# Transformer layer: gated convolution, latent attention, routed experts, final normalisation

A Trainium2 kernel in raw Bass, and a series of changes to it. Each change is traced through the code, then its result is given.

The kernel runs as a chain of blocks: input normalisation and gated projection, depthwise convolution with query and key projections, attention, merge, routing, experts and the final normalisation. Inside a block the sync, Pool, scalar, vector and tensor engines run their own streams, and counted semaphores order every hand-over; SBUF buffers opened in a block are given back at its end and reused by the next. In `expert_block` the value `m`, read from `n_blocks`, sets the number of 128-row blocks to `m + 2`: Pool gathers token rows, sync streams weights through a ring of four slots, and the scalar stream stores each result block to `y_dram`. `final_block` gathers two rows of `y_dram` per token through `dest`, adds them to the scaled `h1`, normalises and writes the output.

## The inputs

The reference program's inputs, by name, type and shape:

~~~text
x: float32 [1, 1024, 1024]
meta_tokens: float32 [16, 1024]
ln_in_g: float32 [1024]
ln_in_b: float32 [1024]
w_in: float32 [1, 1024, 1696]
conv_w: float32 [1, 31, 512]
conv_b: float32 [1, 512]
conv_ln_g: float32 [1, 512]
conv_ln_b: float32 [1, 512]
q_norm_g: float32 [1, 384]
w_uq: float32 [1, 384, 768]
kv_norm_g: float32 [1, 256]
w_ukv: float32 [1, 256, 1024]
conv_out_g: float32 [1, 512]
attn_out_g: float32 [1, 512]
w_o: float32 [1, 1024, 1024]
ln1_g: float32 [1, 1024]
ln1_b: float32 [1, 1024]
w_rg: float32 [1, 1024, 4]
b_rg: float32 [1, 4]
w_re: float32 [1, 1024, 32]
b_re: float32 [1, 32]
w_gate: float32 [1, 32, 1024, 256]
w_up: float32 [1, 32, 1024, 256]
w_down: float32 [1, 32, 256, 1024]
ln2_g: float32 [1, 1024]
ln2_b: float32 [1, 1024]
~~~

## The kernel

This version passes the check below. Parts that the changes do not touch are left out, as marked.

~~~python
import concourse.bass as bass
from concourse import mybir
from contextlib import ExitStack
import numpy as np
F32 = mybir.dt.float32
I32 = mybir.dt.int32
ALU = mybir.AluOpType
ACT = mybir.ActivationFunctionType
AX = mybir.AxisListType
P = 128
D = 1024
T = 1024
NT = T // P
META = 16
KD = D // P
C = 512
NC4 = C // P
TAPS = 31
CHUNK = 64
H = 8
NOPE, ROPE, VD = 64, 32, 64
QK = NOPE + ROPE
QL, KVL = 384, 256
ZR = QL + KVL + ROPE
G, EG, E = 4, 8, 32
F = 256
MAXB = E + 2 * T // P - 1
ALPHA = float(np.float32(2.0 ** 0.25))
EPS = 1e-5
PAD = TAPS - 1 - META
UW = PAD + META + T
WGU, WDN = KD * 2 * F, (F // P) * D
WE = WGU + WDN
RING = 4
K_ID = 0
K_TRI = K_ID + P
K_ONE = K_TRI + P
K_COS = K_ONE + P
K_SIN = K_COS + (NT + 1) * ROPE
K_IOTA = K_SIN + (NT + 1) * ROPE
K_MASK = K_IOTA + P
K_NEG = K_MASK + P
K_TOK = K_NEG + CHUNK
K_DESC = K_TOK + NT
K_MH = K_DESC + EG
K_EPS = K_MH + NT
K_END = K_EPS + 1
# ... lines 48 to 69 left out
    def __init__(self, engine, semaphore):
        self.engine, self.semaphore, self.count = engine, semaphore, 0
# ... lines 72 to 74 left out
        self.engine.wait_ge(self.semaphore, self.count)
def inverse_root(pool, chain, const, out, var, scale):
    r, n = out.shape
    chain(pool.tensor_scalar(out, var, scale, EPS, ALU.mult, ALU.add))
    return pool.tensor_tensor(out, out, const[:r, K_MH:K_MH + n], ALU.pow)
def rows(t):
    return META if t == 0 else P
def col(t):
    return 0 if t == 0 else META + P * (t - 1)
def input_block(nc, a, ps, const, hT, u, h_dram, y_dram):
    ctx = ExitStack()
    with ctx:
        sb = lambda n, s, d=F32: ctx.enter_context(nc.sbuf_tensor(n, s, d))
        sem = lambda n: ctx.enter_context(nc.semaphore(n))
        x_t = sb("x_t", [P, 2, D])
        h_t = sb("h_t", [P, 2, D])
        g_in = sb("g_in", [P, D])
        b_in = sb("b_in", [P, D])
        w_c = sb("w_c", [P, NC4, KD * 2 * P])
        sg = sb("sg", [P, 2, 512])
        stats = sb("stats", [P, 2, 12])
        mv = sb("mv", [P, 2, 2])
        rstd = sb("rstd", [P, 2, 1])
        zeros = sb("zeros", [P, D])
        ident = const[:, K_ID:K_ID + P]
        consts_in, w_in = sem("a_consts_in"), [sem(f"a_w_in{c}") for c in range(NC4)]
        x_in = [sem("a_x_in0"), sem("a_x_in1")]
        stats_done, rstd_done, normed, scaled, h_done = (sem("a_" + n) for n in ("stats", "rstd", "normed", "scaled", "h"))
        h_out = [sem("a_h_out0"), sem("a_h_out1")]
        transposed, hT_act, hT_dve = (sem("a_" + n) for n in ("transposed", "hT_act", "hT_dve"))
        gate_done, sig_done, u_done, link = (sem("a_" + n) for n in ("gate", "sig", "u", "link"))
        zeroed, plink, zeros_out = sem("a_zeroed"), sem("a_plink"), sem("a_zeros_out")
        block = ctx.enter_context(nc.Block())
        units = [(0, 0)] + [(n, c) for n in range(2) for c in range(NC4)]
        @block.sync
        def _(sp):
            sp.dma_start(const[:, :], a["consts"]).then_inc(consts_in, 16)
            for t in range(NT + 1):
                if t >= 2:
                    sp.wait_ge(normed, t - 1)
                src = a["meta_tokens"] if t == 0 else a["x"][0, P * (t - 1):P * t, :]
                sp.dma_start(x_t[:rows(t), t % 2, :], src).then_inc(x_in[t % 2], 16)
                if t == 0:
                    sp.dma_start(g_in[:, :], a["ln_in_g"].rearrange("(a n) -> a n", a=1).broadcast_to([P, D])).then_inc(consts_in, 16)
                    sp.dma_start(b_in[:, :], a["ln_in_b"].rearrange("(a n) -> a n", a=1).broadcast_to([P, D])).then_inc(consts_in, 16)
                if t >= 2:
                    sp.wait_ge(h_done, t - 1)
                    if t >= 3:
                        sp.dma_start(h_dram[P * (t - 3):P * (t - 2), :], h_t[:, t % 2, :]).then_inc(h_out[t % 2], 16)
            for t in (NT - 1, NT):
                sp.wait_ge(h_done, t + 1)
                sp.dma_start(h_dram[P * (t - 1):P * t, :], h_t[:, t % 2, :]).then_inc(h_out[t % 2], 16)
            sp.wait_ge(h_out[0], 16 * (NT // 2))
            sp.wait_ge(h_out[1], 16 * (NT // 2))
        @block.gpsimd
        def _(pool):
            chain = Chain(pool, plink)
            pool.memset(u[:, :, 0:PAD], 0.0).then_inc(zeroed, 1)
            pool.memset(zeros[:, :], 0.0).then_inc(zeroed, 1)
            pool.wait_ge(consts_in, 48)
            for t in range(NT + 1):
                r = rows(t)
                pool.wait_ge(stats_done, t + 1)
                inverse_root(pool, chain, const, rstd[:r, t % 2, :], mv[:r, t % 2, 1:2], 1.0).then_inc(rstd_done, 1)
                pool.wait_ge(scaled, t + 1)
                pool.tensor_tensor(h_t[:r, t % 2, :], h_t[:r, t % 2, :], b_in[:r, :], ALU.add).then_inc(h_done, 1)
        def take(eng, ns, t, half, done):
            r = rows(t)
# ... lines 143 to 150 left out
        def _(dve):
            chain = Chain(dve, link)
            def gated(j):
                n, c = units[j]
                dve.wait_ge(sig_done, j + 1)
                if j == 0:
                    nc.vector.tensor_tensor(u[:, :, PAD:PAD + META], ps[:, 2, 0:64].rearrange("p (c t) -> p c t", t=META),
                                            sg[:, 0, 0:64].rearrange("p (c t) -> p c t", t=META), ALU.mult).then_inc(u_done, 1)
                else:
                    at = PAD + META + 512 * n
# ... lines 161 to 180 left out
                if t >= 1:
                    take(dve, nc.vector, t - 1, 1, hT_dve)
            take(dve, nc.vector, NT, 1, hT_dve)
            for j in range(len(units)):
                gated(j)
        @block.scalar
        def _(act):
            for c in range(NC4):
                act.dma_start(w_c[:, c, :], a["w_conv_in"][:, c, :]).then_inc(w_in[c], 16)
            act.wait_ge(zeroed, 2)
            act.dma_start(y_dram[E * P:MAXB * P, :].rearrange("(b p) d -> p b d", p=P),
                          zeros[:, :].unsqueeze(1).broadcast_to([P, MAXB - E, D])).then_inc(zeros_out, 16)
            for t in range(NT + 1):
                take(act, nc.scalar, t, 0, hT_act)
            for j in range(len(units)):
                act.wait_ge(gate_done, j + 1)
                if j >= 2:
                    act.wait_ge(u_done, j - 1)
                src, dst = (ps[:, 3, 0:64], sg[:, 0, 0:64]) if j == 0 else (ps[:, 3 + 2 * (j % 2), :], sg[:, j % 2, :])
                nc.scalar.activation(dst, src, ACT.Sigmoid).then_inc(sig_done, 1)
            act.wait_ge(zeros_out, 16)
        @block.tensor
        def _(pe):
            pe.wait_ge(consts_in, 48)
            for t in range(NT + 1):
                r = rows(t)
                pe.wait_ge(h_done, t + 1)
                if t >= 1:
                    pe.wait_ge(hT_act, t)
                    pe.wait_ge(hT_dve, t)
                for k in range(KD):
                    last = nc.tensor.transpose(ps[:, k // 4, (k % 4) * P:(k % 4) * P + r], h_t[:r, t % 2, k * P:(k + 1) * P],
                                               ident[:r, :r])
                last.then_inc(transposed, 1)
            pe.wait_ge(hT_act, NT + 1)
            pe.wait_ge(hT_dve, NT + 1)
            for j, (n, c) in enumerate(units):
                if j >= 2:
                    pe.wait_ge(u_done, j - 1)
                    pe.wait_ge(sig_done, j - 1)
                if j == 0:
                    for c0 in range(NC4):
                        pe.wait_ge(w_in[c0], 16)
                        for part in range(2):
                            for k in range(KD):
                                w = w_c[:, c0, k * 2 * P + part * P:k * 2 * P + (part + 1) * P]
                                last = nc.tensor.matmul(ps[:, 2 + part, c0 * META:(c0 + 1) * META], w, hT[:, k, 0:META],
                                                        start=(k == 0), stop=(k == KD - 1))
                else:
                    at = META + 512 * n
                    for part in range(2):
                        for k in range(KD):
                            w = w_c[:, c, k * 2 * P + part * P:k * 2 * P + (part + 1) * P]
                            last = nc.tensor.matmul(ps[:, 2 + 2 * (j % 2) + part, :], w, hT[:, k, at:at + 512],
                                                    start=(k == 0), stop=(k == KD - 1))
                last.then_inc(gate_done, 1)
def tap(nc, chain, u, acc, cw, c, k):
    if k == 0:
        chain(nc.vector.tensor_scalar(acc[:, c, :], u[:, c, 0:T], cw[:, c, 0:1], cw[:, c, TAPS:TAPS + 1], ALU.mult, ALU.add))
    else:
        chain(nc.vector.scalar_tensor_tensor(acc[:, c, :], u[:, c, k:k + T], cw[:, c, k:k + 1], acc[:, c, :], ALU.mult, ALU.add))
def mixer_block(nc, a, ps, const, hT, u, acc, cw, qT, kT, v_all, v_meta, z, zT, q_t, k_t):
    ctx = ExitStack()
    with ctx:
        sb = lambda n, s, d=F32: ctx.enter_context(nc.sbuf_tensor(n, s, d))
        sem = lambda n: ctx.enter_context(nc.semaphore(n))
        w_z = sb("w_z", [P, KD, ZR])
        w_q = sb("w_q", [P, 3, H * QK])
        w_kv = acc[:, 2:4, :]
        qg = sb("qg", [P, 5])
        ssq = sb("ssq", [P, 2, 2])
        rr = sb("rr", [P, 2, 2])
        ra = sb("ra", [P, H, ROPE])
        rb = sb("rb", [P, H, ROPE])
        ka = sb("ka", [P, ROPE])
        kb = sb("kb", [P, ROPE])
        ident = const[:, K_ID:K_ID + P]
        w_ready, wz_ready, vm_in = sem("b_w"), sem("b_wz"), sem("b_vm")
        folded, z_mm, z_sq, z_copied, z_cp2, r_done = (sem("b_" + n) for n in ("folded", "z", "z_sq", "z_cp", "z_cp2", "r"))
        zT_mm, zT_a, zT_d = (sem("b_" + n) for n in ("zT_mm", "zT_a", "zT_d"))
        q_mm, kv_mm, q_ev, k_ev, v_ev, roped = (sem("b_" + n) for n in ("q_mm", "kv_mm", "q_ev", "k_ev", "v_ev", "roped"))
        tq_mm, tk_mm, tq_ev, tk_ev, pl, vl = (sem("b_" + n) for n in ("tq_mm", "tk_mm", "tq_ev", "tk_ev", "pl", "vl"))
        block = ctx.enter_context(nc.Block())
        NS = NT + 1
        @block.sync
        def _(sp):
            sp.dma_start(w_z[:, :, :], a["w_z"]).then_inc(wz_ready, 16)
            sp.dma_start(w_q[:, :, :], a["w_q"]).then_inc(w_ready, 16)
            sp.dma_start(w_kv[:, :, :], a["w_kv"]).then_inc(w_ready, 16)
            sp.dma_start(qg[:, :], a["qkv_g"]).then_inc(w_ready, 16)
            sp.dma_start(cw[:, :, :], a["conv_wb"]).then_inc(w_ready, 16)
            for h in range(H):
                if h == 0:
                    sp.wait_ge(v_ev, 1)
                    sp.wait_ge(folded, 6)
                sp.dma_start(v_meta[META * h:META * (h + 1), VD * h:VD * (h + 1)],
                             v_all[:META, 0, VD * h:VD * (h + 1)]).then_inc(vm_in, 16)
            sp.wait_ge(vm_in, 16 * H)
        @block.gpsimd
        def _(pool):
# ... lines 281 to 283 left out
            for k in range(2):
                pool.tensor_scalar(w_kv[:, k, :], w_kv[:, k, :], qg[:, 3 + k:4 + k], None, ALU.mult).then_inc(folded, 1)
            pool.memset(v_meta[:, :], 0.0).then_inc(folded, 1)
            chain = Chain(pool, pl)
            for t in range(NS):
# ... lines 289 to 304 left out
                pool.tensor_tensor(k_t[:r, :, NOPE:NOPE + half], one(ka, 0), one(kb, half), ALU.subtract)
                pool.tensor_tensor(k_t[:r, :, NOPE + half:QK], one(kb, 0), one(ka, half), ALU.add).then_inc(roped, 1)
                if t >= 1:
                    pool.wait_ge(q_ev, 2 * t)
# ... lines 309 to 312 left out
                    pool.tensor_tensor(q_t[:r, :, NOPE:NOPE + half], ra[:r, :, 0:half], rb[:r, :, half:ROPE], ALU.subtract)
                    pool.tensor_tensor(q_t[:r, :, NOPE + half:QK], rb[:r, :, 0:half], ra[:r, :, half:ROPE], ALU.add).then_inc(roped, 1)
        @block.scalar
        def _(act):
            for t in range(NS + 1):
                if t < NS:
                    r = rows(t)
                    act.wait_ge(z_mm, t + 1)
                    if t:
                        act.wait_ge(zT_mm, t)
                        act.wait_ge(roped, 1 if t == 1 else 2 * t - 2)
                        nc.scalar.activation(z[:r, 0:QL], ps[:r, 0, 0:QL], ACT.Copy).then_inc(z_copied, 1)
                        act.wait_ge(z_copied, t)
                        nc.scalar.activation(ps[:r, 0, 0:QL], ps[:r, 0, 0:QL], ACT.Square, accum_out=ssq[:r, t % 2, 0:1])
                    nc.scalar.activation(z[:r, QL:ZR], ps[:r, 1, 0:KVL + ROPE], ACT.Copy).then_inc(z_cp2, 1)
                    act.wait_ge(z_cp2, t + 1)
                    nc.scalar.activation(ps[:r, 1, 0:KVL], ps[:r, 1, 0:KVL], ACT.Square, accum_out=ssq[:r, t % 2, 1:2]).then_inc(z_sq, 1)
                if t >= 1:
                    e = t - 1
                    r = rows(e)
                    act.wait_ge(r_done, e + 1)
                    if e:
                        act.wait_ge(q_mm, e)
                        if e >= 2:
                            act.wait_ge(tq_mm, e - 1)
                        for b in range(2):
                            nc.scalar.activation(q_t[:r, 4 * b:4 * b + 4, :].rearrange("p h d -> p (h d)"), ps[:r, 4 + b, 0:4 * QK],
                                                 ACT.Copy, scale=rr[:r, e % 2, 0:1]).then_inc(q_ev, 1)
                    act.wait_ge(kv_mm, e + 1)
                    if e:
                        act.wait_ge(tk_mm, e)
                    nc.scalar.activation(k_t[:r, :, 0:NOPE], ps[:r, 6, :].rearrange("p (h d) -> p h d", d=NOPE), ACT.Copy,
                                         scale=rr[:r, e % 2, 1:2]).then_inc(k_ev, 1)
                    nc.scalar.activation(v_all[:r, e, :], ps[:r, 7, :], ACT.Copy, scale=rr[:r, e % 2, 1:2]).then_inc(v_ev, 1)
        taps = [(c, k) for c in range(2) for k in range(TAPS)]
        @block.vector
        def _(dve):
            done = 0
            dve.wait_ge(w_ready, 64)
            dve.wait_ge(wz_ready, 16)
            chain = Chain(dve, vl)
            for t in range(NS + 1):
                if t < NS:
                    r = rows(t)
                    dve.wait_ge(zT_mm, t + 1)
                    if t >= 1:
                        dve.wait_ge(kv_mm, t)
                    if t:
                        nc.vector.tensor_copy(zT[:, 0:3, 0:r], ps[:, 2, 0:3 * P].rearrange("p (k t) -> p k t", t=P)[:, :, 0:r]).then_inc(zT_d, 1)
                    nc.vector.tensor_copy(zT[:, 3:5, 0:r], ps[:, 3, 0:2 * P].rearrange("p (k t) -> p k t", t=P)[:, :, 0:r]).then_inc(zT_a, 1)
                if t >= 1 and t <= NS:
                    e = t - 1
                    r = rows(e)
                    if e:
                        dve.wait_ge(tq_mm, e)
                        for b in range(2):
                            nc.vector.tensor_copy(qT[:, 4 * b:4 * b + 4, P * (e - 1):P * e],
                                                  ps[:QK, 2 + b, :].rearrange("p (h t) -> p h t", t=P)).then_inc(tq_ev, 1)
                    dve.wait_ge(tk_mm, e + 1)
                    for b in range(2):
                        nc.vector.tensor_copy(kT[:, 4 * b:4 * b + 4, col(e):col(e) + r],
                                              ps[:QK, 6 + b, :].rearrange("p (h t) -> p h t", t=P)[:, :, 0:r]).then_inc(tk_ev, 1)
                upto = len(taps) * (t + 1) // (NS + 1)
                while done < upto:
                    tap(nc, chain, u, acc, cw, *taps[done])
                    done += 1
# ... lines 379 to 443 left out
def attention_block(nc, ps, const, u, acc, cw, qT, kT, v_all, v_meta, o_all, p, pT):
    ctx = ExitStack()
    with ctx:
        sb = lambda n, s, d=F32: ctx.enter_context(nc.sbuf_tensor(n, s, d))
        sem = lambda n: ctx.enter_context(nc.semaphore(n))
# ... lines 449 to 460 left out
        NU = len(units)
# ... lines 462 to 465 left out
        def dve_evacs(n):
            return sum(i >= 4 for i, _ in units[:n])
# ... lines 468 to 530 left out
        def _(act):
            for n, (i, h) in enumerate(units):
                if h == 0:
                    act.wait_ge(m_mm, i + 1)
                    if i >= 1:
                        act.wait_ge(m_arg, i)
                    nc.scalar.activation(m_s[:, :, :], ps[:, 7, 0:P].rearrange("p (h k) -> p h k", k=META), ACT.Copy).then_inc(m_copied, 1)
                    if i >= 2:
                        act.wait_ge(o_done, i - 1)
                act.wait_ge(biased, n + 1)
                if n >= 2:
                    act.wait_ge(t_mm, n - 1)
                keys = P * (i + 1)
                src = ps[:, 2 * (n % 2):2 * (n % 2) + 2, :].rearrange("p b n -> p (b n)")[:, 0:keys]
                nc.scalar.activation(p[:, n % 2, 0:keys], src, ACT.Exp, bias=bias[:, h:h + 1], scale=scale,
                                     accum_out=sums[:, i % 2, h:h + 1]).then_inc(exp_done, 1)
                if h == H - 1:
                    act.wait_ge(m_arg, i + 1)
                    nc.scalar.activation(m_p[:, :, :], m_p[:, :, :], ACT.Exp).then_inc(m_exp, 1)
                act.wait_ge(t_mm, n + 1)
                if n >= 2:
                    act.wait_ge(pv_mm, n - 1)
                m = min(4, i + 1)
                nc.scalar.activation(pT[:, n % 2, 0:m, :].rearrange("p k t -> p (k t)"), ps[:, 4, 0:m * P], ACT.Copy).then_inc(ev_act, 1)
                if h == 0 and i >= 1:
                    act.wait_ge(m_t, i)
                    nc.scalar.activation(m_pT[:, :], ps[:, 7, 0:P], ACT.Copy).then_inc(m_tc, 1)
            act.wait_ge(m_t, NT)
            nc.scalar.activation(m_pT[:, :], ps[:, 7, 0:P], ACT.Copy).then_inc(m_tc, 1)
# ... lines 560 to 609 left out
def merge_block(nc, a, ps, const, acc, o_all, h_dram, h1, h1_dram, logits):
    ctx = ExitStack()
    with ctx:
        sb = lambda n, s, d=F32: ctx.enter_context(nc.sbuf_tensor(n, s, d))
        sem = lambda n: ctx.enter_context(nc.semaphore(n))
# ... lines 615 to 642 left out
        def _(sp):
            sp.dma_start(cg[:, :, :], a["conv_ln"]).then_inc(w_in, 16)
            sp.dma_start(g_o[:, :], a["out_g"]).then_inc(w_in, 16)
            sp.dma_start(w_o[:, :, :], a["w_o"]).then_inc(w_in, 16)
            sp.dma_start(w_r[:, :, :], a["w_r"]).then_inc(w_in, 16)
            sp.dma_start(g1[:, :], a["ln1_g"].broadcast_to([P, D])).then_inc(w_in, 16)
            sp.dma_start(b1[:, :], a["ln1_b"].broadcast_to([P, D])).then_inc(w_in, 16)
            for t in range(NT):
                if t >= 1:
                    sp.wait_ge(y_done, 2 * t)
                sp.dma_start(res[:, :], h_dram[P * t:P * (t + 1), :]).then_inc(h_in, 16)
                if t >= 1:
                    sp.wait_ge(h1_done, t)
                    if t >= 2:
                        sp.wait_ge(h1_out, 16 * (t - 1))
                    sp.dma_start(h1_dram[P * (t - 1):P * t, :], h1[:, t - 1, :]).then_inc(h1_out, 16)
            sp.wait_ge(h1_done, NT)
            sp.wait_ge(h1_out, 16 * (NT - 1))
            sp.dma_start(h1_dram[P * (NT - 1):P * NT, :], h1[:, NT - 1, :]).then_inc(h1_out, 16)
            sp.wait_ge(h1_out, 16 * NT)
        @block.gpsimd
        def _(pool):
            chain = Chain(pool, plink)
            pool.wait_ge(w_in, 96)
            for k in range(KD):
                pool.tensor_scalar(w_o[:, k, :], w_o[:, k, :], g_o[:, k:k + 1], None, ALU.mult).then_inc(wo_folded, 1)
            pool.wait_ge(rc_ev, 2)
            inverse_root(pool, chain, const, rc[:, :], rc[:, :], 1.0 / C).then_inc(rc_done, 1)
            pool.wait_ge(o_sq, NT)
            inverse_root(pool, chain, const, ra[:, :], ra[:, :], 1.0 / C).then_inc(rc_done, 1)
            for t in range(NT):
                pool.wait_ge(h_in, 16 * (t + 1))
                pool.tensor_scalar(res[:, :], res[:, :], ALPHA, None, ALU.mult).then_inc(res_done, 1)
                pool.wait_ge(stats_done, t + 1)
                inverse_root(pool, chain, const, rstd[:, :], mv[:, 1:2], 1.0).then_inc(rstd_done, 1)
                pool.wait_ge(gained, t + 1)
                pool.tensor_tensor(h1[:, t, :], h1[:, t, :], b1[:, :], ALU.add).then_inc(h1_done, 1)
        @block.vector
        def _(dve):
            chain = Chain(dve, link)
            for n in range(2):
                at = slice(512 * n, 512 * (n + 1))
                dve.wait_ge(sum_mm, n + 1)
                for c in range(NC4):
                    nc.vector.scalar_tensor_tensor(acc[:, c, at], ps[:, n, :], -1.0 / C, acc[:, c, at], ALU.mult, ALU.add).then_inc(centred, 1)
            for n in range(2):
                at = slice(512 * n, 512 * (n + 1))
# ... lines 690 to 692 left out
                for c in range(NC4):
                    dve.wait_ge(centred, NC4 * n + c + 1)
                    nc.vector.tensor_tensor(acc[:, c, at], acc[:, c, at], rs[:, n, :], ALU.mult).then_inc(scaled, 1)
                dve.wait_ge(csum_mm, n + 1)
                nc.vector.tensor_copy(rc[:, 4 * n:4 * n + 4], ps[:, 4, 4 * n:4 * n + 4]).then_inc(rc_ev, 1)
            for t in range(NT + 1):
                if t < NT:
# ... lines 700 to 716 left out
                    dve.wait_ge(rstd_done, t + 1)
                    nc.vector.tensor_scalar(h1[:, t, :], y_t[:, :], mv[:, 0:1], rstd[:, :], ALU.subtract, ALU.mult).then_inc(normed, 1)
                    dve.wait_ge(normed, t + 1)
                    nc.vector.tensor_tensor(h1[:, t, :], h1[:, t, :], g1[:, :], ALU.mult).then_inc(gained, 1)
                if t >= 1:
                    dve.wait_ge(hT_mm, t)
# ... lines 723 to 725 left out
                    dve.wait_ge(lg_mm, t)
                    nc.vector.tensor_copy(logits[:, t - 1, :], ps[:, 7, 0:G + E]).then_inc(lg_ev, 1)
        @block.scalar
        def _(act):
            act.wait_ge(w_in, 96)
            for n in range(2):
                at = slice(512 * n, 512 * (n + 1))
                for c in range(NC4):
                    act.wait_ge(centred, NC4 * n + c + 1)
                    if n:
                        act.wait_ge(var_mm, n)
                    nc.scalar.activation(sq[:, c, :], acc[:, c, at], ACT.Square).then_inc(squared, 1)
                act.wait_ge(var_mm, n + 1)
                nc.scalar.activation(rs[:, n, :], ps[:, 2 + n, :], ACT.Sqrt, scale=1.0 / C,
                                     bias=const[:, K_EPS:K_EPS + 1]).then_inc(var_ev, 1)
            for t in range(NT):
                if t >= NC4:
                    act.wait_ge(o_sq, t - 3)
                nc.scalar.activation(sq[:, t % NC4, :], o_all[:, t, :], ACT.Square, accum_out=ra[:, t:t + 1]).then_inc(o_sq, 1)
            for n in range(2):
                at = slice(512 * n, 512 * (n + 1))
                for c in range(NC4):
                    act.wait_ge(scaled, NC4 * n + c + 1)
                    nc.scalar.activation(acc[:, c, at], acc[:, c, at], ACT.Silu, scale=cg[:, 0, c:c + 1], bias=cg[:, 1, c:c + 1]).then_inc(silu, 1)
                for c in range(NC4):
                    act.wait_ge(silu, NC4 * n + c + 1)
                    if n:
                        act.wait_ge(csum_mm, n)
                    if n == 0 and c == 0:
                        act.wait_ge(o_sq, NT)
                    nc.scalar.activation(sq[:, c, :], acc[:, c, at], ACT.Square).then_inc(c_sq, 1)
            for t in range(NT + 1):
                if t < NT:
                    act.wait_ge(oT_mm, t + 1)
                    if t >= 1:
                        act.wait_ge(ya_mm, t)
                    nc.scalar.activation(oT[:, :, :].rearrange("p k t -> p (k t)"), ps[:, 4, :], ACT.Copy).then_inc(oT_ev, 1)
                if t >= 1:
                    act.wait_ge(hT_mm, t)
                    if t >= 2:
                        act.wait_ge(lg_mm, t - 1)
                    nc.scalar.activation(hT1[:, 0:4, :].rearrange("p k t -> p (k t)"), ps[:, 5, :], ACT.Copy).then_inc(hT_a, 1)
# ... lines 768 to 830 left out
def route_block(nc, a, ps, const, logits, comb, dest, token_of, expert_of, n_blocks):
    ctx = ExitStack()
    with ctx:
        sb = lambda n, s, d=F32: ctx.enter_context(nc.sbuf_tensor(n, s, d))
        sem = lambda n: ctx.enter_context(nc.semaphore(n))
# ... lines 836 to 847 left out
        A = sb("A", [P, 2, NT, G, EG])
        M = sb("M", [P, NT, E])
# ... lines 850 to 870 left out
        def _(sp):
            sp.dma_start(rb[:, :], a["b_r"].broadcast_to([P, G + E])).then_inc(bias_in, 16)
            sp.wait_ge(bias_in, 16)
        @block.scalar
        def _(act):
            act.wait_ge(args, 2)
            nc.scalar.activation(expo[:, :, :], expo[:, :, :], ACT.Exp).then_inc(exps, 1)
        @block.tensor
        def _(pe):
            pe.wait_ge(mset, 1)
            flat = M[:, :, :].rearrange("p t e -> p (t e)")
            nc.tensor.matmul(ps[:, 0, 0:NT * E], const[:, K_TRI:K_TRI + P], flat, start=True, stop=True)
            nc.tensor.matmul(ps[:, 1, 0:NT * E], const[:, K_ONE:K_ONE + P], flat, start=True, stop=True).then_inc(counted, 1)
            for n in range(2 * NT):
                pe.wait_ge(made, n + 1)
                last = nc.tensor.matmul(ps[:, 2, 0:MAXB + 1], sel[:, n % 2, :], blk[:, n % 2, :], start=(n == 0), stop=(n == 2 * NT - 1))
                last.then_inc(used, 1)
        @block.vector
        def _(dve):
# ... lines 890 to 956 left out
            for n in range(2 * NT):
                j, t = n // NT, n % NT
                if n >= 2:
                    dve.wait_ge(used, n - 1)
                v.tensor_scalar(sel[:, n % 2, :], io(P), pp[:, j, t:t + 1], None, ALU.is_equal)
                v.tensor_scalar(blk[:, n % 2, :], io(MAXB + 1), bb[:, j, t:t + 1], const[:, K_TOK + t:K_TOK + t + 1],
                                ALU.is_equal, ALU.mult).then_inc(made, 1)
            chain(v.tensor_copy(of1[0:1, 0:E], const[0:1, K_IOTA:K_IOTA + E]))
            tt(of[0:1, :, :], incl[0:1, :].unsqueeze(1).broadcast_to([1, 16, E]),
               const[0:1, K_IOTA:K_IOTA + 16].unsqueeze(2).broadcast_to([1, 16, E]), ALU.is_le)
            chain(v.reduce_sum(of1[0:1, E:E + 16], of[0:1, :, :], AX.X))
            chain(v.tensor_scalar(expert_of[0:1, :], of1[0:1, :], float(E - 1), None, ALU.min))
            chain(v.tensor_scalar(n_blocks[0:1, 0:1], incl[0:1, E - 1:E], float(E - 2), None, ALU.add))
            dve.wait_ge(used, 2 * NT)
            chain(v.tensor_copy(token_of[:, :], ps[:, 2, 0:MAXB + 1]))
def expert_block(nc, a, ps, const, h1_dram, y_dram, token_of, expert_of, n_blocks):
    ctx = ExitStack()
    with ctx:
        sb = lambda n, s, d=F32: ctx.enter_context(nc.sbuf_tensor(n, s, d))
        sem = lambda n: ctx.enter_context(nc.semaphore(n))
        gu_w = sb("gu_w", [P, RING * WGU])
        dn_w = sb("dn_w", [P, RING * WDN])
        x = sb("x_rows", [P, D])
        xT = sb("xT", [P, KD, P])
        sg = sb("sg_e", [P, F])
# ... lines 982 to 992 left out
        def _(sp):
            m = blocks(sp)
            def load(e, at):
                sp.dma_start(gu_w[:, ds(at, WGU)], a["w_gate_up"][ds(e, 1), :, :].rearrange("a p n -> p (a n)")).then_inc(gu_in, 16)
            def load_down(e, at):
                sp.dma_start(dn_w[:, ds(at, WDN)], a["w_down_t"][ds(e, 1), :, :].rearrange("a p n -> p (a n)")).then_inc(dn_in, 16)
            for b in range(RING):
                if b:
                    sp.wait_ge(gu_in, 16 * b)
                load(b, b * WGU)
                if b:
                    sp.wait_ge(dn_in, 16 * b)
                load_down(b, b * WDN)
            with sp.Fori(1, m + 2 - (RING - 1)) as used:
                b = used + (RING - 1)
                e = sp.value_load(expert_of[0:1, ds(b, 1)], min_val=0, max_val=E - 1)
                slot = sp.snap(b % RING)
                sp.wait_ge(gu_in, b * 16)
                sp.wait_ge(gu_mm, used)
                load(e, slot * WGU)
                sp.wait_ge(dn_in, b * 16)
                sp.wait_ge(dn_mm, used)
                load_down(e, slot * WDN)
        @block.gpsimd
        def _(pool):
            m = blocks(pool)
            def gather(b):
                if b:
                    pool.wait_ge(tx_mm, b)
                pool.indirect_dma_start(out=x[:, :], out_offset=None, in_=h1_dram,
                                        in_offset=bass.IndirectOffsetOnAxis(ap=token_of[:, b:b + 1], axis=0)).then_inc(x_in, 16)
            for b in range(E):
                gather(b)
            for b in range(E, MAXB):
                with pool.If(m > b - 2):
                    gather(b)
            pool.wait_ge(y_out, m * 16 + 32)
        @block.scalar
        def _(act):
            m = blocks(act)
            def x_part(b):
                act.wait_ge(tx_mm, b + 1)
                nc.scalar.activation(xT[:, 0:4, :].rearrange("p k t -> p (k t)"), ps[:, 1, :], ACT.Copy).then_inc(xT_a, 1)
            def h_part(b):
                act.wait_ge(th_mm, b + 1)
                nc.scalar.activation(hT[:, :, :].rearrange("p k t -> p (k t)"), ps[:, 3, 0:2 * P], ACT.Copy).then_inc(hT_ev, 1)
            def y_part(b, first):
                act.wait_ge(dn_mm, b + 1)
                if not first:
                    act.wait_ge(y_out, b * 16)
                nc.scalar.activation(y[:, 0:512], ps[:, 4, :], ACT.Copy).then_inc(y_a, 1)
                act.wait_ge(y_a, b + 1)
                act.wait_ge(y_d, b + 1)
                act.dma_start(y_dram[ds(b * P, P), :], y[:, :]).then_inc(y_out, 16)
            def silu(b):
                act.wait_ge(gu_mm, b + 1)
                nc.scalar.activation(sg[:, :], ps[:, 0, 0:F], ACT.Silu).then_inc(sg_done, 1)
# ... lines 1050 to 1060 left out
            with act.Fori(3, m + 2) as b:
                x_part(b)
                y_part(b - 2, False)
                h_part(b - 1)
                act.wait_ge(hh_done, b)
                silu(b)
            y_part(m, False)
            h_part(m + 1)
            y_part(m + 1, False)
        @block.vector
        def _(dve):
            m = blocks(dve)
            def x_part(b):
                dve.wait_ge(tx_mm, b + 1)
                nc.vector.tensor_copy(xT[:, 4:8, :].rearrange("p k t -> p (k t)"), ps[:, 2, :]).then_inc(xT_d, 1)
            def y_part(b, first):
                dve.wait_ge(dn_mm, b + 1)
                if not first:
                    dve.wait_ge(y_out, b * 16)
                nc.vector.tensor_copy(y[:, 512:1024], ps[:, 5, :]).then_inc(y_d, 1)
            def hidden(b, first):
                dve.wait_ge(sg_done, b + 1)
                if not first:
                    dve.wait_ge(th_mm, b)
                nc.vector.tensor_tensor(hh[:, :], sg[:, :], ps[:, 0, F:2 * F], ALU.mult).then_inc(hh_done, 1)
            x_part(0)
            hidden(0, True)
            x_part(1)
            hidden(1, False)
            x_part(2)
            y_part(0, True)
            hidden(2, False)
            with dve.Fori(3, m + 2) as b:
                x_part(b)
                y_part(b - 2, False)
                hidden(b, False)
            y_part(m, False)
            y_part(m + 1, False)
        @block.tensor
        def _(pe):
            m = blocks(pe)
            def turn_x(b):
# ... lines 1103 to 1105 left out
                last.then_inc(tx_mm, 1)
            def gate_up(b, slot, first):
                pe.wait_ge(gu_in, b * 16 + 16)
                pe.wait_ge(xT_a, b + 1)
                pe.wait_ge(xT_d, b + 1)
# ... lines 1111 to 1116 left out
            def turn_h(b):
# ... lines 1118 to 1120 left out
                last.then_inc(th_mm, 1)
            def down(b, slot, first):
                pe.wait_ge(dn_in, b * 16 + 16)
                pe.wait_ge(hT_ev, b + 1)
                if not first:
# ... lines 1126 to 1149 left out
def final_block(nc, a, ps, const, h1, y_dram, comb, dest, out):
    ctx = ExitStack()
    with ctx:
        sb = lambda n, s, d=F32: ctx.enter_context(nc.sbuf_tensor(n, s, d))
        sem = lambda n: ctx.enter_context(nc.semaphore(n))
# ... lines 1155 to 1166 left out
        def _(sp):
            sp.dma_start(g2[:, :], a["ln2_g"].broadcast_to([P, D])).then_inc(g_in, 16)
            sp.dma_start(b2[:, :], a["ln2_b"].broadcast_to([P, D])).then_inc(g_in, 16)
            for t in range(NT):
                sp.wait_ge(done, t + 1)
                sp.dma_start(out[0, P * t:P * (t + 1), :], h1[:, t, :]).then_inc(out_s, 16)
            sp.wait_ge(out_s, 16 * NT)
        @block.gpsimd
        def _(pool):
            for t in range(NT):
                for j in range(2):
                    pool.indirect_dma_start(out=yy[:, t, j, :], out_offset=None, in_=y_dram,
                                            in_offset=bass.IndirectOffsetOnAxis(ap=dest[:, j, t:t + 1], axis=0)).then_inc(y_in[t], 16)
            chain = Chain(pool, plink)
            pool.wait_ge(g_in, 32)
            for t in range(NT):
                pool.wait_ge(stats_done, t + 1)
                inverse_root(pool, chain, const, rstd[:, :], mv[:, 1:2], 1.0).then_inc(rstd_done, 1)
                pool.wait_ge(gained, t + 1)
                pool.tensor_tensor(h1[:, t, :], h1[:, t, :], b2[:, :], ALU.add).then_inc(done, 1)
        @block.scalar
        def _(act):
            for t in range(NT):
                nc.scalar.activation(h1[:, t, :], h1[:, t, :], ACT.Copy, scale=ALPHA).then_inc(ah, 1)
        @block.vector
        def _(dve):
            v = nc.vector
            chain = Chain(dve, link)
            dve.wait_ge(g_in, 32)
            for t in range(NT):
                dve.wait_ge(y_in[t], 32)
                dve.wait_ge(ah, t + 1)
                chain(v.scalar_tensor_tensor(h1[:, t, :], yy[:, t, 0, :], comb[:, 0, t:t + 1], h1[:, t, :], ALU.mult, ALU.add))
                chain(v.scalar_tensor_tensor(h1[:, t, :], yy[:, t, 1, :], comb[:, 1, t:t + 1], h1[:, t, :], ALU.mult, ALU.add))
                for b in range(2):
                    chain(v.bn_stats(stats[:, 6 * b:6 * b + 6], h1[:, t, 512 * b:512 * (b + 1)]))
                v.bn_aggr(mv[:, :], stats[:, :]).then_inc(stats_done, 1)
                dve.wait_ge(rstd_done, t + 1)
                chain(v.tensor_scalar(h1[:, t, :], h1[:, t, :], mv[:, 0:1], rstd[:, :], ALU.subtract, ALU.mult))
                v.tensor_tensor(h1[:, t, :], h1[:, t, :], g2[:, :], ALU.mult).then_inc(gained, 1)
def program(nc, a, out):
    h_dram = nc.dram_tensor("h_dram", [T, D], F32, kind="Internal").ap()
    h1_dram = nc.dram_tensor("h1_dram", [T, D], F32, kind="Internal").ap()
    y_dram = nc.dram_tensor("y_dram", [MAXB * P, D], F32, kind="Internal").ap()
    ps = nc.alloc_psum_tensor("ps", [P, 8, 512], F32)
    with (nc.sbuf_tensor("const", [P, K_END], F32) as const, nc.sbuf_tensor("logits", [P, NT, G + E], F32) as logits,
          nc.sbuf_tensor("h1", [P, NT, D], F32) as h1):
        early, at = h1[:, :, :].rearrange("p t d -> p (t d)"), 0
        def piece(*dims):
            nonlocal at
            size = int(np.prod(dims))
            v = early[:, at:at + size]
            at += size
            if len(dims) == 2:
                v = v.rearrange("p (a b) -> p a b", a=dims[0])
            return v
        u, cw, v_meta = piece(NC4, UW), piece(NC4, TAPS + 1), piece(H * VD)
        z, zT, q_t, k_t = piece(ZR), piece(5, P), piece(H, QK), piece(H, QK)
        assert at <= NT * D
        with nc.sbuf_tensor("acc", [P, NC4, T], F32) as acc, nc.sbuf_tensor("hT", [P, KD, META + T], F32) as hT:
            flat = hT[:, :, :].rearrange("p k t -> p (k t)")
            o_all = flat[:, 0:NT * C].rearrange("p (t c) -> p t c", c=C)
            p = flat[:, NT * C:NT * C + 2 * T].rearrange("p (b n) -> p b n", b=2)
            pT = flat[:, NT * C + 2 * T:NT * C + 4 * T].rearrange("p (b k n) -> p b k n", b=2, n=P)
            input_block(nc, a, ps, const, hT, u, h_dram, y_dram)
            with (nc.sbuf_tensor("qT", [QK, H, T], F32) as qT, nc.sbuf_tensor("kT", [QK, H, META + T], F32) as kT,
                  nc.sbuf_tensor("v_all", [P, NT + 1, H * VD], F32) as v_all):
                mixer_block(nc, a, ps, const, hT, u, acc, cw, qT, kT, v_all, v_meta, z, zT, q_t, k_t)
                attention_block(nc, ps, const, u, acc, cw, qT, kT, v_all, v_meta, o_all, p, pT)
            merge_block(nc, a, ps, const, acc, o_all, h_dram, h1, h1_dram, logits)
        with (nc.sbuf_tensor("comb", [P, 2, NT], F32) as comb,
              nc.sbuf_tensor("dest", [P, 2, NT], I32) as dest, nc.sbuf_tensor("token_of", [P, MAXB + 1], I32) as token_of,
              nc.sbuf_tensor("expert_of", [1, MAXB + 1], I32) as expert_of, nc.sbuf_tensor("n_blocks", [1, 1], I32) as n_blocks):
            route_block(nc, a, ps, const, logits, comb, dest, token_of, expert_of, n_blocks)
            expert_block(nc, a, ps, const, h1_dram, y_dram, token_of, expert_of, n_blocks)
            final_block(nc, a, ps, const, h1, y_dram, comb, dest, out)
def kernel(**inputs):
    import numpy as _np
    import concourse.bacc as _bacc
    from concourse import mybir as _mybir
    from concourse.bass_utils import run_bass_kernel_spmd as _run
    i = {k: _np.asarray(v) for k, v in inputs.items()}
    tile = lambda w: w.reshape(w.shape[0] // P, P, -1).transpose(1, 0, 2)
    w_in = i["w_in"][0]
    conv = tile(w_in[:, :2 * C]).reshape(P, KD, 2, NC4, P).transpose(0, 3, 1, 2, 4).reshape(P, NC4, KD * 2 * P)
# ... lines 1252 to 1273 left out
    aps = {k[:-3]: nc.dram_tensor(k, v.shape, _mybir.dt.from_np(v.dtype), kind="ExternalInput").ap() for k, v in arrays.items()}
    out = nc.dram_tensor("out_0", (1, T, D), _mybir.dt.float32, kind="ExternalOutput").ap()
# ... lines 1276 to 1279 left out
~~~

## The check

Each version is built for the chip and then run in the instruction-level simulator with its race detector on. The run must end, and the outputs must be finite and agree with the reference within bounds. A version can fail by a data race (a PSUM bank conflict among them), a semaphore race, a deadlock, NaN or inf, wrong values, a read of memory that it has not written, or a refusal by the build. The simulator fills memory that was never written with NaN and refuses most reads of bytes that still belong to an earlier tile.

## Change 1, to the kernel above

~~~diff
--- before.py
+++ after.py
@@ -81,7 +81,7 @@
     return META if t == 0 else P
 def col(t):
     return 0 if t == 0 else META + P * (t - 1)
-def input_block(nc, a, ps, const, hT, u, h_dram, y_dram):
+def input_block(nc, a, ps, const, hT, u, h_dram):
     ctx = ExitStack()
     with ctx:
         sb = lambda n, s, d=F32: ctx.enter_context(nc.sbuf_tensor(n, s, d))
@@ -95,7 +95,6 @@
         stats = sb("stats", [P, 2, 12])
         mv = sb("mv", [P, 2, 2])
         rstd = sb("rstd", [P, 2, 1])
-        zeros = sb("zeros", [P, D])
         ident = const[:, K_ID:K_ID + P]
         consts_in, w_in = sem("a_consts_in"), [sem(f"a_w_in{c}") for c in range(NC4)]
         x_in = [sem("a_x_in0"), sem("a_x_in1")]
@@ -103,7 +102,7 @@
         h_out = [sem("a_h_out0"), sem("a_h_out1")]
         transposed, hT_act, hT_dve = (sem("a_" + n) for n in ("transposed", "hT_act", "hT_dve"))
         gate_done, sig_done, u_done, link = (sem("a_" + n) for n in ("gate", "sig", "u", "link"))
-        zeroed, plink, zeros_out = sem("a_zeroed"), sem("a_plink"), sem("a_zeros_out")
+        zeroed, plink = sem("a_zeroed"), sem("a_plink")
         block = ctx.enter_context(nc.Block())
         units = [(0, 0)] + [(n, c) for n in range(2) for c in range(NC4)]
         @block.sync
@@ -130,7 +129,6 @@
         def _(pool):
             chain = Chain(pool, plink)
             pool.memset(u[:, :, 0:PAD], 0.0).then_inc(zeroed, 1)
-            pool.memset(zeros[:, :], 0.0).then_inc(zeroed, 1)
             pool.wait_ge(consts_in, 48)
             for t in range(NT + 1):
                 r = rows(t)
@@ -187,9 +185,6 @@
         def _(act):
             for c in range(NC4):
                 act.dma_start(w_c[:, c, :], a["w_conv_in"][:, c, :]).then_inc(w_in[c], 16)
-            act.wait_ge(zeroed, 2)
-            act.dma_start(y_dram[E * P:MAXB * P, :].rearrange("(b p) d -> p b d", p=P),
-                          zeros[:, :].unsqueeze(1).broadcast_to([P, MAXB - E, D])).then_inc(zeros_out, 16)
             for t in range(NT + 1):
                 take(act, nc.scalar, t, 0, hT_act)
             for j in range(len(units)):
@@ -198,7 +193,6 @@
                     act.wait_ge(u_done, j - 1)
                 src, dst = (ps[:, 3, 0:64], sg[:, 0, 0:64]) if j == 0 else (ps[:, 3 + 2 * (j % 2), :], sg[:, j % 2, :])
                 nc.scalar.activation(dst, src, ACT.Sigmoid).then_inc(sig_done, 1)
-            act.wait_ge(zeros_out, 16)
         @block.tensor
         def _(pe):
             pe.wait_ge(consts_in, 48)
@@ -1026,7 +1020,6 @@
             for b in range(E, MAXB):
                 with pool.If(m > b - 2):
                     gather(b)
-            pool.wait_ge(y_out, m * 16 + 32)
         @block.scalar
         def _(act):
             m = blocks(act)
@@ -1067,6 +1060,7 @@
             y_part(m, False)
             h_part(m + 1)
             y_part(m + 1, False)
+            act.wait_ge(y_out, act.snap(m * 16 + 32))
         @block.vector
         def _(dve):
             m = blocks(dve)
@@ -1228,7 +1222,7 @@
             o_all = flat[:, 0:NT * C].rearrange("p (t c) -> p t c", c=C)
             p = flat[:, NT * C:NT * C + 2 * T].rearrange("p (b n) -> p b n", b=2)
             pT = flat[:, NT * C + 2 * T:NT * C + 4 * T].rearrange("p (b k n) -> p b k n", b=2, n=P)
-            input_block(nc, a, ps, const, hT, u, h_dram, y_dram)
+            input_block(nc, a, ps, const, hT, u, h_dram)
             with (nc.sbuf_tensor("qT", [QK, H, T], F32) as qT, nc.sbuf_tensor("kT", [QK, H, META + T], F32) as kT,
                   nc.sbuf_tensor("v_all", [P, NT + 1, H * VD], F32) as v_all):
                 mixer_block(nc, a, ps, const, hT, u, acc, cw, qT, kT, v_all, v_meta, z, zT, q_t, k_t)
~~~

The change drops the zero fill of `y_dram` and its `zeros` buffer from `input_block`, and moves the closing wait on `y_out` in `expert_block` from the Pool stream to the scalar stream. Two things are to be checked: whether every `y_dram` row that `final_block` gathers through `dest` has been written, and whether the scalar wait on `y_out` orders all stores before the Pool gathers in `final_block`.

Pool gathers blocks 0 to 31 always and blocks 32 to 46 under `with pool.If(m > b - 2)`, so the last block is m + 1. The scalar loop `with act.Fori(3, m + 2) as b` calls `y_part(b - 2, False)` for blocks 1 to m - 1, then `y_part(m, False)` and `y_part(m + 1, False)` follow; block 1 waits for `y_out` at 16, so block 0 was stored too. Every row of these m + 2 blocks is written. A `dest` index beyond them would have fetched a zero row in place of an expert's term in the kernel above, which agrees with the reference, so no gather needs the fill.

The m + 2 stores add 16 each, which is m * 16 + 32, the value in `act.wait_ge(y_out, act.snap(m * 16 + 32))`. The Trainium skill's DMA page says the full increment means the data has landed. The block's end joins the streams, just as `sp.wait_ge(h1_out, 16 * NT)` in `merge_block` covers Pool's later gather of `h1_dram`. All stores precede the gathers in `final_block`.

Verdict: it passes the check.

Result: the version passed the check.

## Change 2, to the kernel above

This one passes the check and is taken as given; a later change starts from it.

~~~diff
--- before.py
+++ after.py
@@ -1003,16 +1003,19 @@
                 if b:
                     sp.wait_ge(dn_in, 16 * b)
                 load_down(b, b * WDN)
-            with sp.Fori(1, m + 2 - (RING - 1)) as used:
-                b = used + (RING - 1)
+            with sp.Fori(RING, m + 2) as b:
                 e = sp.value_load(expert_of[0:1, ds(b, 1)], min_val=0, max_val=E - 1)
                 slot = sp.snap(b % RING)
-                sp.wait_ge(gu_in, b * 16)
+                gu_at, dn_at = sp.snap(slot * WGU), sp.snap(slot * WDN)
+                landed, used = sp.snap(b * 16), sp.snap(b - (RING - 1))
+                w_at = sp.snap(e * (P * WGU))
+                to_dn = dn_w[:, ds(dn_at, WDN)]
+                sp.wait_ge(gu_in, landed)
                 sp.wait_ge(gu_mm, used)
-                load(e, slot * WGU)
-                sp.wait_ge(dn_in, b * 16)
+                load(e, gu_at)
+                sp.wait_ge(dn_in, landed)
                 sp.wait_ge(dn_mm, used)
-                load_down(e, slot * WDN)
+                load_down(e, dn_at)
         @block.gpsimd
         def _(pool):
             m = blocks(pool)
~~~

## Change 3, on top of change 2

~~~diff
--- before.py
+++ after.py
@@ -81,7 +81,7 @@
     return META if t == 0 else P
 def col(t):
     return 0 if t == 0 else META + P * (t - 1)
-def input_block(nc, a, ps, const, hT, u, h_dram, y_dram):
+def input_block(nc, a, ps, const, hT, u, h_dram):
     ctx = ExitStack()
     with ctx:
         sb = lambda n, s, d=F32: ctx.enter_context(nc.sbuf_tensor(n, s, d))
@@ -95,7 +95,6 @@
         stats = sb("stats", [P, 2, 12])
         mv = sb("mv", [P, 2, 2])
         rstd = sb("rstd", [P, 2, 1])
-        zeros = sb("zeros", [P, D])
         ident = const[:, K_ID:K_ID + P]
         consts_in, w_in = sem("a_consts_in"), [sem(f"a_w_in{c}") for c in range(NC4)]
         x_in = [sem("a_x_in0"), sem("a_x_in1")]
@@ -103,7 +102,7 @@
         h_out = [sem("a_h_out0"), sem("a_h_out1")]
         transposed, hT_act, hT_dve = (sem("a_" + n) for n in ("transposed", "hT_act", "hT_dve"))
         gate_done, sig_done, u_done, link = (sem("a_" + n) for n in ("gate", "sig", "u", "link"))
-        zeroed, plink, zeros_out = sem("a_zeroed"), sem("a_plink"), sem("a_zeros_out")
+        zeroed, plink = sem("a_zeroed"), sem("a_plink")
         block = ctx.enter_context(nc.Block())
         units = [(0, 0)] + [(n, c) for n in range(2) for c in range(NC4)]
         @block.sync
@@ -130,7 +129,6 @@
         def _(pool):
             chain = Chain(pool, plink)
             pool.memset(u[:, :, 0:PAD], 0.0).then_inc(zeroed, 1)
-            pool.memset(zeros[:, :], 0.0).then_inc(zeroed, 1)
             pool.wait_ge(consts_in, 48)
             for t in range(NT + 1):
                 r = rows(t)
@@ -187,9 +185,6 @@
         def _(act):
             for c in range(NC4):
                 act.dma_start(w_c[:, c, :], a["w_conv_in"][:, c, :]).then_inc(w_in[c], 16)
-            act.wait_ge(zeroed, 2)
-            act.dma_start(y_dram[E * P:MAXB * P, :].rearrange("(b p) d -> p b d", p=P),
-                          zeros[:, :].unsqueeze(1).broadcast_to([P, MAXB - E, D])).then_inc(zeros_out, 16)
             for t in range(NT + 1):
                 take(act, nc.scalar, t, 0, hT_act)
             for j in range(len(units)):
@@ -198,7 +193,6 @@
                     act.wait_ge(u_done, j - 1)
                 src, dst = (ps[:, 3, 0:64], sg[:, 0, 0:64]) if j == 0 else (ps[:, 3 + 2 * (j % 2), :], sg[:, j % 2, :])
                 nc.scalar.activation(dst, src, ACT.Sigmoid).then_inc(sig_done, 1)
-            act.wait_ge(zeros_out, 16)
         @block.tensor
         def _(pe):
             pe.wait_ge(consts_in, 48)
@@ -1070,6 +1064,7 @@
             y_part(m, False)
             h_part(m + 1)
             y_part(m + 1, False)
+            act.wait_ge(y_out, act.snap(m * 16 + 32))
         @block.vector
         def _(dve):
             m = blocks(dve)
@@ -1231,7 +1226,7 @@
             o_all = flat[:, 0:NT * C].rearrange("p (t c) -> p t c", c=C)
             p = flat[:, NT * C:NT * C + 2 * T].rearrange("p (b n) -> p b n", b=2)
             pT = flat[:, NT * C + 2 * T:NT * C + 4 * T].rearrange("p (b k n) -> p b k n", b=2, n=P)
-            input_block(nc, a, ps, const, hT, u, h_dram, y_dram)
+            input_block(nc, a, ps, const, hT, u, h_dram)
             with (nc.sbuf_tensor("qT", [QK, H, T], F32) as qT, nc.sbuf_tensor("kT", [QK, H, META + T], F32) as kT,
                   nc.sbuf_tensor("v_all", [P, NT + 1, H * VD], F32) as v_all):
                 mixer_block(nc, a, ps, const, hT, u, acc, cw, qT, kT, v_all, v_meta, z, zT, q_t, k_t)
~~~

The change removes the zero fill of `y_dram` and the `zeros` buffer from `input_block`, and adds a closing scalar wait on `y_out` beside the Pool one in `expert_block`. Two things are to be checked: whether the stores of `y_part` bring `y_out` to `m * 16 + 32` for both waits, and whether `final_block` reads through `dest` only `y_dram` rows that those stores wrote.

The scalar stream stores blocks 1 to m - 1 in `with act.Fori(3, m + 2) as b`, then blocks m and m + 1; `y_part(1, False)` waits for `y_out` at 16, so block 0's store came before. That is m + 2 stores of 16, or m * 16 + 32. Pool and scalar both wait for exactly this count, and a wait takes nothing from a semaphore. Pool's wait stands after its last `gather(b)` and the scalar one after its last `y_part`, so neither holds back work that the count needs, and both end.

Rows of blocks 0 to m + 1 are all stored, and Pool, which gathers blocks 0 to 31 always and later ones under `with pool.If(m > b - 2)`, feeds tokens into exactly those blocks. The removed fill reached only rows from `E * P` = 4096 upward, with zeros. In the version it starts from, which agrees with the reference, a `dest` index past block m + 1 would have drawn zeros where an expert's output belongs, so no index points there. Nothing else reads `zeros` or waits on `zeros_out`, and `final_block` meets only stored rows.

Verdict: it passes the check.

Result: the version passed the check.

## Change 4, to the kernel above

~~~diff
--- before.py
+++ after.py
@@ -1026,7 +1026,6 @@
             for b in range(E, MAXB):
                 with pool.If(m > b - 2):
                     gather(b)
-            pool.wait_ge(y_out, m * 16 + 32)
         @block.scalar
         def _(act):
             m = blocks(act)
~~~

The change deletes the Pool stream's wait for `y_out` to reach `m * 16 + 32` at the end of `expert_block`. Two things are to be checked: whether the last gather into `x` has landed and been consumed before `expert_block` ends, and whether the last store of `y_part` into `y_dram` is known to have landed before `final_block` gathers from it.

Every `gather(b)` with b above 0 waits for `tx_mm` at b, and `x_part(b)` on the scalar and vector streams waits for `tx_mm` at b + 1. Their loops reach b = m + 1, so both have seen m + 2 turns of `x` before they end. The deleted line waits on `y_out`, not on anything of `x`, so this place holds.

`y_part(b, first)` issues `act.dma_start(y_dram[ds(b * P, P), :], y[:, :])` with 16 on `y_out`. The only other printed waits on `y_out` are those that open the next turn, `y_out` at `b * 16`. The largest is in `y_part(m + 1, False)`: m * 16 + 16, which covers blocks 0 to m. The store of block m + 1 then raises `y_out` to m * 16 + 32, and no stream waits for that.

The block's end joins the engines, but here the scalar stream's last store is ordered only by a wait on its semaphore. Pool at once issues `indirect_dma_start` from `y_dram` on another queue, and the Trainium skill's DMA page says the ordering a kernel author has between two DMAs is the completion semaphore. The gather races with the last store.

Verdict: it fails with a data race.

Result: the version failed with a data race.

~~~text
RaceCondition: Single-core race (core 0)
READ(y_dram) without proper synchronization with prior op WRITE(y_dram) that updates f_y_out to 560, but this READ only waited on f_y_out >= 544. Both are SDMA packets (numbered per (queue, engine) ring, over the whole run, in the order their producers registered them): prior is packets on HWDGE queue of Activation (qActDynamicHW) engines 0,1,2,3,4,5,6,7,8,9,10,11,12,13,14,15 (#39 on engine 0); current is packet #47 on SWDGE queue 0 (qPoolDynamic) engine 8: different DMA queues, and nothing but a waited semaphore orders packets across queues. Remedy: wait the earlier DMA's semaphore before iss [cut]
[cut]
~~~

## Change 5, to the kernel above

~~~diff
--- before.py
+++ after.py
@@ -198,7 +198,6 @@
                     act.wait_ge(u_done, j - 1)
                 src, dst = (ps[:, 3, 0:64], sg[:, 0, 0:64]) if j == 0 else (ps[:, 3 + 2 * (j % 2), :], sg[:, j % 2, :])
                 nc.scalar.activation(dst, src, ACT.Sigmoid).then_inc(sig_done, 1)
-            act.wait_ge(zeros_out, 16)
         @block.tensor
         def _(pe):
             pe.wait_ge(consts_in, 48)
~~~

The change deletes the scalar stream's wait on `zeros_out` at the end of `input_block`, after the DMA that fills the tail of `y_dram` from `zeros`. Two things are to be checked: whether that DMA has finished reading `zeros` before its SBUF bytes are reused, and whether the zero fill is ordered before the stores of `expert_block` into the same `y_dram` rows.

The fill reads `zeros` 15 times, once for each block from 32 to 46, and its only completion signal is 16 on `zeros_out`. The deleted line was the one wait on that semaphore. `zeros` closes with `input_block`. Per partition, `const`, `logits`, `h1`, `acc` and `hT` take 88804 bytes; the buffers ahead of `zeros` take 61560 more, so it lies at about 150364 to 154460. Next `qT` takes 32768 bytes from 88804 and `kT` 33280 from 121572, so `zeros` lies inside `kT`, in heads 6 and 7. The vector copy into `kT[:, 4 * b:4 * b + 4, col(e):col(e) + r]` for e = 0, b = 1 writes head 7's first 16 columns, at about 150692. Nothing orders this write after the fill's read.

The second place holds: `y_part` stores into rows from 4096 on only after waits on `y_out` for earlier stores, which follow the fill on the same queue and the same 16 engines, and the Trainium skill's DMA page says the semaphore increment lands only after every earlier write from that SDMA engine. The write of `kT` in `mixer_block` meets the race.

Verdict: it fails with a data race.

Result: the version failed with a data race.

~~~text
RaceCondition: Single-core race (core 0)
WRITE(kT) without proper synchronization with prior op READ(zeros) that updates a_zeros_out to 16, but this WRITE only waited on a_zeros_out >= 0. The prior op is SDMA packets on HWDGE queue of Activation (qActDynamicHW) engines 0,1,2,3,4,5,6,7,8,9,10,11,12,13,14,15 (#4 on engine 0).
Prior Instruction I-307 : ACT DMACopy wait:S[a_zeroed]>=2 out=[dt.float32@y_dram_set+4194304:[[1024, 128], [131072, 15], [1, 1024]]] in=[dt.float32@zeros_set:[[1024, 128], [0, 15], [1, 1024]]] queue=qActDynamicHW mode=Copy oob_is_err=True cce_op=AluOpType.bypass single_packet=False ant_dge_precooked=True  update:S[a_zeros_out]+=16
Current Instruction I-1054 : DVE TensorCopy out=[dt.float32@kT_set+4160:[[8320, 96], [1040, 4], [1, 16]]] in=[dt.float32@ps_set+3584:[[4096, 96], [128, 4], [1, 16]]]  update:S[b_tk_ev]++1
~~~

## Change 6, on top of change 3

~~~diff
--- before.py
+++ after.py
@@ -233,7 +233,7 @@
         chain(nc.vector.tensor_scalar(acc[:, c, :], u[:, c, 0:T], cw[:, c, 0:1], cw[:, c, TAPS:TAPS + 1], ALU.mult, ALU.add))
     else:
         chain(nc.vector.scalar_tensor_tensor(acc[:, c, :], u[:, c, k:k + T], cw[:, c, k:k + 1], acc[:, c, :], ALU.mult, ALU.add))
-def mixer_block(nc, a, ps, const, hT, u, acc, cw, qT, kT, v_all, v_meta, z, zT, q_t, k_t):
+def mixer_block(nc, a, ps, const, hT, u, acc, cw, qT, kT, v_all, v_meta):
     ctx = ExitStack()
     with ctx:
         sb = lambda n, s, d=F32: ctx.enter_context(nc.sbuf_tensor(n, s, d))
@@ -242,8 +242,12 @@
         w_q = sb("w_q", [P, 3, H * QK])
         w_kv = acc[:, 2:4, :]
         qg = sb("qg", [P, 5])
+        z = sb("z", [P, ZR])
+        zT = sb("zT", [P, 5, P])
         ssq = sb("ssq", [P, 2, 2])
         rr = sb("rr", [P, 2, 2])
+        q_t = sb("q_t", [P, H, QK])
+        k_t = sb("k_t", [P, H, QK])
         ra = sb("ra", [P, H, ROPE])
         rb = sb("rb", [P, H, ROPE])
         ka = sb("ka", [P, ROPE])
@@ -733,9 +737,7 @@
                 nc.scalar.activation(rs[:, n, :], ps[:, 2 + n, :], ACT.Sqrt, scale=1.0 / C,
                                      bias=const[:, K_EPS:K_EPS + 1]).then_inc(var_ev, 1)
             for t in range(NT):
-                if t >= NC4:
-                    act.wait_ge(o_sq, t - 3)
-                nc.scalar.activation(sq[:, t % NC4, :], o_all[:, t, :], ACT.Square, accum_out=ra[:, t:t + 1]).then_inc(o_sq, 1)
+                nc.scalar.activation(sq[:, 0, :], o_all[:, t, :], ACT.Square, accum_out=ra[:, t:t + 1]).then_inc(o_sq, 1)
             for n in range(2):
                 at = slice(512 * n, 512 * (n + 1))
                 for c in range(NC4):
@@ -963,7 +965,7 @@
             chain(v.tensor_scalar(n_blocks[0:1, 0:1], incl[0:1, E - 1:E], float(E - 2), None, ALU.add))
             dve.wait_ge(used, 2 * NT)
             chain(v.tensor_copy(token_of[:, :], ps[:, 2, 0:MAXB + 1]))
-def expert_block(nc, a, ps, const, h1_dram, y_dram, token_of, expert_of, n_blocks):
+def expert_block(nc, a, ps, const, h1, h1_dram, y_dram, comb, dest, token_of, expert_of, n_blocks, out):
     ctx = ExitStack()
     with ctx:
         sb = lambda n, s, d=F32: ctx.enter_context(nc.sbuf_tensor(n, s, d))
@@ -1003,7 +1005,6 @@
                 gu_at, dn_at = sp.snap(slot * WGU), sp.snap(slot * WDN)
                 landed, used = sp.snap(b * 16), sp.snap(b - (RING - 1))
                 w_at = sp.snap(e * (P * WGU))
-                to_dn = dn_w[:, ds(dn_at, WDN)]
                 sp.wait_ge(gu_in, landed)
                 sp.wait_ge(gu_mm, used)
                 load(e, gu_at)
@@ -1023,7 +1024,6 @@
             for b in range(E, MAXB):
                 with pool.If(m > b - 2):
                     gather(b)
-            pool.wait_ge(y_out, m * 16 + 32)
         @block.scalar
         def _(act):
             m = blocks(act)
@@ -1207,37 +1207,28 @@
     h1_dram = nc.dram_tensor("h1_dram", [T, D], F32, kind="Internal").ap()
     y_dram = nc.dram_tensor("y_dram", [MAXB * P, D], F32, kind="Internal").ap()
     ps = nc.alloc_psum_tensor("ps", [P, 8, 512], F32)
-    with (nc.sbuf_tensor("const", [P, K_END], F32) as const, nc.sbuf_tensor("logits", [P, NT, G + E], F32) as logits,
-          nc.sbuf_tensor("h1", [P, NT, D], F32) as h1):
-        early, at = h1[:, :, :].rearrange("p t d -> p (t d)"), 0
-        def piece(*dims):
-            nonlocal at
-            size = int(np.prod(dims))
-            v = early[:, at:at + size]
-            at += size
-            if len(dims) == 2:
-                v = v.rearrange("p (a b) -> p a b", a=dims[0])
-            return v
-        u, cw, v_meta = piece(NC4, UW), piece(NC4, TAPS + 1), piece(H * VD)
-        z, zT, q_t, k_t = piece(ZR), piece(5, P), piece(H, QK), piece(H, QK)
-        assert at <= NT * D
+    with nc.sbuf_tensor("const", [P, K_END], F32) as const, nc.sbuf_tensor("logits", [P, NT, G + E], F32) as logits:
         with nc.sbuf_tensor("acc", [P, NC4, T], F32) as acc, nc.sbuf_tensor("hT", [P, KD, META + T], F32) as hT:
             flat = hT[:, :, :].rearrange("p k t -> p (k t)")
             o_all = flat[:, 0:NT * C].rearrange("p (t c) -> p t c", c=C)
             p = flat[:, NT * C:NT * C + 2 * T].rearrange("p (b n) -> p b n", b=2)
             pT = flat[:, NT * C + 2 * T:NT * C + 4 * T].rearrange("p (b k n) -> p b k n", b=2, n=P)
-            input_block(nc, a, ps, const, hT, u, h_dram)
-            with (nc.sbuf_tensor("qT", [QK, H, T], F32) as qT, nc.sbuf_tensor("kT", [QK, H, META + T], F32) as kT,
-                  nc.sbuf_tensor("v_all", [P, NT + 1, H * VD], F32) as v_all):
-                mixer_block(nc, a, ps, const, hT, u, acc, cw, qT, kT, v_all, v_meta, z, zT, q_t, k_t)
-                attention_block(nc, ps, const, u, acc, cw, qT, kT, v_all, v_meta, o_all, p, pT)
-            merge_block(nc, a, ps, const, acc, o_all, h_dram, h1, h1_dram, logits)
-        with (nc.sbuf_tensor("comb", [P, 2, NT], F32) as comb,
+            with nc.sbuf_tensor("u", [P, NC4, UW], F32) as u, nc.sbuf_tensor("cw", [P, NC4, TAPS + 1], F32) as cw:
+                input_block(nc, a, ps, const, hT, u, h_dram)
+                with (nc.sbuf_tensor("qT", [QK, H, T], F32) as qT, nc.sbuf_tensor("kT", [QK, H, META + T], F32) as kT,
+                      nc.sbuf_tensor("v_all", [P, NT + 1, H * VD], F32) as v_all,
+                      nc.sbuf_tensor("v_meta", [P, H * VD], F32) as v_meta):
+                    mixer_block(nc, a, ps, const, hT, u, acc, cw, qT, kT, v_all, v_meta)
+                    attention_block(nc, ps, const, u, acc, cw, qT, kT, v_all, v_meta, o_all, p, pT)
+            with nc.sbuf_tensor("h1", [P, NT, D], F32) as h1:
+                merge_block(nc, a, ps, const, acc, o_all, h_dram, h1, h1_dram, logits)
+                h1_at = h1
+        with (nc.sbuf_tensor("h1b", [P, NT, D], F32) as h1b, nc.sbuf_tensor("comb", [P, 2, NT], F32) as comb,
               nc.sbuf_tensor("dest", [P, 2, NT], I32) as dest, nc.sbuf_tensor("token_of", [P, MAXB + 1], I32) as token_of,
               nc.sbuf_tensor("expert_of", [1, MAXB + 1], I32) as expert_of, nc.sbuf_tensor("n_blocks", [1, 1], I32) as n_blocks):
             route_block(nc, a, ps, const, logits, comb, dest, token_of, expert_of, n_blocks)
-            expert_block(nc, a, ps, const, h1_dram, y_dram, token_of, expert_of, n_blocks)
-            final_block(nc, a, ps, const, h1, y_dram, comb, dest, out)
+            expert_block(nc, a, ps, const, h1b, h1_dram, y_dram, comb, dest, token_of, expert_of, n_blocks, out)
+            final_block(nc, a, ps, const, h1b, y_dram, comb, dest, out)
 def kernel(**inputs):
     import numpy as _np
     import concourse.bacc as _bacc
~~~

The change gives the tensors that shared `h1` their own storage, uses `h1b` after `merge_block`, drops `to_dn` and Pool's `y_out` wait, and sends every `o_all` square to `sq[:, 0, :]` without a wait. Two things are to be checked: whether successive writes of `sq[:, 0, :]` are ordered, and whether `final_block` finds in `h1b` the rows written to `h1`.

In the version it starts from, the squares of `o_all` rotate over four slots, `sq[:, t % NC4, :]`, and from t = 4 each waits for `o_sq` at t - 3, which is the completion of its slot's earlier square. Now all eight write `sq[:, 0, :]`, and the scalar stream has no wait between them. At t = 1 the write goes out with no wait on `o_sq` at 1, so it is not ordered behind t = 0's write to the same 512 elements. The Trainium skill's VectorE page, whose measurement includes a ScalarE accumulator output, says same-engine sequence alone does not make a read after a write safe; the race detector asks for the same order between two writes, and the removed wait gave it. This is a race on `sq` in `merge_block`.

These squares are scratch: only `ra[:, t:t + 1]` is kept, in distinct columns, and the next write of `sq[:, 0, :]` waits for `o_sq` at `NT`. No printed line reads these elements between the two writes; the detector's rule is what breaks.

`h1b` is a second fault: `merge_block` fills `h1`, nothing copies it, and `final_block` scales unwritten `h1b`. That block runs later, so `sq` is met first.

Verdict: it fails with a data race.

Result: the version failed with a data race.

~~~text
RaceCondition: Single-core race (core 0)
WRITE(sq) without proper synchronization with prior op WRITE(sq) which is Activation instruction #253, but this WRITE is only synchronized with Activation instructions through #251.
Prior Instruction I-4401 : ACT Activation out=[dt.float32@sq_set:[[2048, 128], [1, 512]], dt.float32@ra_o_set:[[8, 128], [1, 1]]] in=[dt.float32@hT_set:[[8320, 128], [1, 512]], 0, 1, 0] func=ActivationFunctionType.Square  update:S[d_o_sq]++1
Current Instruction I-4402 : ACT Activation out=[dt.float32@sq_set:[[2048, 128], [1, 512]], dt.float32@ra_o_set+1:[[8, 128], [1, 1]]] in=[dt.float32@hT_set+512:[[8320, 128], [1, 512]], 0, 1, 0] func=ActivationFunctionType.Square  update:S[d_o_sq]++1
~~~
